# A change to a kernel

A Trainium2 kernel in Tile. Each change is traced through the code before it is run; then its result is given, and at the end why.

## The inputs

From the reference program:

~~~python
D_MODEL = 1024
BATCH = 1
SEQ = 1024
DEPTH = 2
CTX_LEN = 256
GRID_W = 64
Q_BLOCK = 128
ROPE_THETA = 10000.0
NORM_EPS = 1e-6
N_MIXERS = 2
GQA_HEADS = 16
GQA_KV_HEADS = 4
GQA_GROUP = GQA_HEADS // GQA_KV_HEADS
GQA_HEAD_DIM = 64
GQA_WIDTH = GQA_HEADS * GQA_HEAD_DIM
GQA_KV_WIDTH = GQA_KV_HEADS * GQA_HEAD_DIM
GQA_IN_COLS = 2 * GQA_KV_WIDTH + 2 * GQA_WIDTH
GQA_CTX_COLS = 2 * GQA_KV_WIDTH
MLA_HEADS = 16
MLA_NOPE = 64
MLA_ROPE = 32
MLA_V = 64
MLA_Q_LORA = 384
MLA_KV_LORA = 256
MLA_WIDTH = MLA_HEADS * MLA_V
MLA_CTX_COLS = MLA_KV_LORA + MLA_ROPE
MLA_IN_COLS = MLA_CTX_COLS + MLA_Q_LORA + MLA_WIDTH
kernel_name = "hybrid_gqa_mla_diffusion_block"
_drawn_inputs = setup_inputs
def setup_inputs(seed: int = 0) -> dict:
    key = jax.random.key(seed)
    ks = jax.random.split(key, 24)
    D = D_MODEL
    return {
        "x": _normal(ks[0], (BATCH, SEQ, D), 1.0),
        "c": _normal(ks[1], (BATCH, D), 1.0),
        "ctx": _normal(ks[2], (BATCH, CTX_LEN, D), 1.0),
        "c_ctx": _normal(ks[3], (D,), 1.0),
        "l0_w_mod": _normal(ks[4], (D, 3 * D), 0.5 * D ** -0.5),
        "l0_b_mod": _normal(ks[5], (3 * D,), 0.01),
        "l0_norm": _gain(ks[6], D),
        "l0_w_in": _normal(ks[7], (D, GQA_IN_COLS), D ** -0.5),
        "l0_q_norm": _gain(ks[8], GQA_HEAD_DIM),
        "l0_k_norm": _gain(ks[9], GQA_HEAD_DIM),
        "l0_w_out": _normal(ks[10], (GQA_WIDTH, D), GQA_WIDTH ** -0.5),
        "l1_w_mod": _normal(ks[11], (D, 3 * D), 0.5 * D ** -0.5),
        "l1_b_mod": _normal(ks[12], (3 * D,), 0.01),
        "l1_norm": _gain(ks[13], D),
        "l1_w_in": _normal(ks[14], (D, MLA_IN_COLS), D ** -0.5),
        "l1_kv_a_norm": _gain(ks[15], MLA_KV_LORA),
        "l1_w_kv_b": _normal(ks[16], (MLA_KV_LORA, MLA_HEADS * (MLA_NOPE + MLA_V)), MLA_KV_LORA ** -0.5),
        "l1_q_a_norm": _gain(ks[17], MLA_Q_LORA),
        "l1_w_q_b": _normal(ks[18], (MLA_Q_LORA, MLA_HEADS * (MLA_NOPE + MLA_ROPE)), MLA_Q_LORA ** -0.5),
        "l1_q_norm": _gain(ks[19], MLA_NOPE + MLA_ROPE),
        "l1_k_nope_norm": _gain(ks[20], MLA_NOPE),
        "l1_k_rope_norm": _gain(ks[21], MLA_ROPE),
        "l1_w_out": _normal(ks[22], (MLA_WIDTH, D), MLA_WIDTH ** -0.5),
    }
def setup_inputs(seed=0):
    import zlib
    import numpy as np
    out = dict(_drawn_inputs(seed))
    spreads = {}
    factors = {'ctx': 8.0,
     'c_ctx': 3.369,
     'l0_b_mod': 8.0,
     'l0_norm': 8.0,
     'l0_q_norm': 8.0,
     'l0_k_norm': 8.0,
     'l1_b_mod': 8.0,
     'l1_norm': 8.0,
     'l1_kv_a_norm': 8.0,
     'l1_q_a_norm': 8.0,
     'l1_w_q_b': 4.025,
     'l1_q_norm': 8.0,
     'l1_k_nope_norm': 8.0,
     'l1_k_rope_norm': 21.726}
    for name, (base, spread) in spreads.items():
        noise = np.random.default_rng([zlib.crc32(name.encode()), seed]).standard_normal(out[name].shape)
        drawn = base * np.exp(spread * noise) if base else spread * noise
        out[name] = __import__('jax').numpy.asarray(drawn.astype(out[name].dtype))
    for name, factor in factors.items():
        out[name] = (out[name] * factor).astype(out[name].dtype)
    return out
~~~

## The kernel

This version passes the check below. Parts that the changes do not touch are left out, as marked.

~~~python
from contextlib import ExitStack
import numpy as np
import concourse.bass as bass
import concourse.tile as tile
from concourse import mybir
from concourse.masks import make_identity
from concourse._compat import with_exitstack
F32 = mybir.dt.float32
F32R = mybir.dt.float32r
BF16 = mybir.dt.bfloat16
AF = mybir.ActivationFunctionType
ALU = mybir.AluOpType
AX = mybir.AxisListType
PSUM = bass.MemoryType.PSUM
DRAM = bass.MemoryType.DRAM
P = 128
D = 1024
KT = D // P
NL = 1024
NC = 256
NT = NL + NC
TL = NL // P
TT = NT // P
EPS = 1e-6
HALF = 512
def raw(ap):
    return ap.bitcast(F32)
@with_exitstack
def hybrid_kernel(ctx: ExitStack, tc: tile.TileContext, ins: dict, out: bass.AP, dbg=None):
    nc = tc.nc
    pe, act, dve, pool, sp = nc.tensor, nc.scalar, nc.vector, nc.gpsimd, nc.sync
    x_in = ins["x"][0]
    ctx_in = ins["ctx"][0]
# ... lines 34 to 40 stand in the diff
    pool.memset(mhalf, -0.5)
    x1d = dram.tile([NT, D], F32, name="x1d")
    gated = [dram.tile([2, D], F32, name=f"gated{i}") for i in range(2)]
    q0h = dram.tile([8, P, NT], F32, name="q0h")
    q0l = dram.tile([8, P, NT], F32, name="q0l")
    k0h = dram.tile([2, P, NT], F32, name="k0h")
# ... lines 47 to 56 left out
    sgd = [dram.tile([8, P, NT], F32, name="sgd0"), dram.tile([8, P, NL], F32, name="sgd1")]
    od = [dram.tile([8, P, NT], F32, name="od0"), dram.tile([8, P, NL], F32, name="od1")]
# ... lines 59 to 61 left out
    def mm3(ps, lh, ll, rh, rl, ks, first=True, last=True):
        ks = list(ks)
# ... lines 64 to 67 left out
    def staged(items, *stages):
        items = list(items)
        held = {}
        for t in range(len(items) + len(stages) - 1):
            for j, stage in enumerate(stages):
                i = t - j
                if 0 <= i < len(items):
                    held[i] = stage(items[i], held.get(i))
    def rstd_of(small, ss, n, tag):
        w = ss.shape[-1]
        ms = small.tile([P, w], F32, name=tag + "_ms", tag=tag + "_ms")
        dve.tensor_scalar(ms, ss, 1.0 / n, EPS, op0=ALU.mult, op1=ALU.add)
        rs = small.tile([P, w], F32, name=tag + "_rs", tag=tag + "_rs")
        pool.tensor_tensor(rs, ms, mhalf[:, :w], op=ALU.pow)
        return rs
    def ring_pair(dtype=F32R):
# ... lines 84 to 90 stand in the diff
        src = w[:, c0:c0 + cols].rearrange("(k p) n -> p k n", p=P)
        wid = min(cols, 1024)
        step = max(1, 1024 // cols)
        for k in range(0, kt, step):
            for c in range(0, cols, wid):
                n = min(step, kt - k)
                r = rawp.tile([P, 1024], F32, name="wraw", tag="wraw")
# ... lines 98 to 105 stand in the diff
    colsT = const.tile([P, 2, 32], F32, name="colsT")
# ... lines 107 to 145 stand in the diff
                sp.dma_start(brow[r:r + 1, :], ins[f"l{l}_b_mod"][2 * D:].rearrange("(o n) -> o n", o=1))
            pg = ps_mod.tile([4, 1024], F32, name="pg", tag="pm")[:2, :]
            for n in range(2):
                ns = slice(n * 512, (n + 1) * 512)
                pe.matmul(pg[:, ns], lhsT=fold, rhs=row[:, ns], start=True, stop=True)
# ... lines 151 to 153 left out
        t = ps_tp.tile([P, 512], F32, name="tp", tag="tp")
# ... lines 155 to 157 left out
        bias = colsT[:, l, 8 * sec:8 * sec + 8].unsqueeze(2).broadcast_to([P, KT, 2])
        if sec == 0:
            dve.tensor_tensor(Bv[l], tv, bias, op=ALU.add)
        else:
            nw = colsT[:, l, 24:32].unsqueeze(2).broadcast_to([P, KT, 2])
# ... lines 163 to 182 stand in the diff
        for k2 in range(KT // 2):
            t = ps_tp.tile([P, 512], F32, name="tp", tag="tp")
            for kk in range(2):
                for j in range(2):
                    k = 2 * k2 + kk
                    pe.transpose(t[:, kk * 256 + j * P: kk * 256 + (j + 1) * P], xs[j][:, k * P:(k + 1) * P], ident)
            h = tmpp.tile([P, 512], F32, name="hmod", tag="w512")
            for kk in range(2):
                k = 2 * k2 + kk
                dve.tensor_scalar(h[:, kk * 256:(kk + 1) * 256], t[:, kk * 256:(kk + 1) * 256],
                                  A[l][:, k, cond:cond + 1], Bv[l][:, k, cond:cond + 1], op0=ALU.mult, op1=ALU.add)
# ... lines 194 to 200 stand in the diff
        return (lambda k: hh[:, k, cs]), (lambda k: hl[:, k, cs])
    def alloc_hT(stl, stc, l):
        lat = stl.enter_context(tc.tile_pool(name=f"hlat{l}", bufs=1, reuse_waits="tile"))
        cxt = stc.enter_context(tc.tile_pool(name=f"hctx{l}", bufs=1, reuse_waits="tile"))
        return ((lat.tile([P, KT, NL], F32R, name="hh"), lat.tile([P, KT, NL], F32R, name="hl")),
                (cxt.tile([P, KT, NC], F32R, name="hhc"), cxt.tile([P, KT, NC], F32R, name="hlc")))
    def gate_slice(l, c, m, s0, n, w, hT, ps_mm, wk):
        hh, hl = hT[0 if s0 < NL else 1]
        hs = slice(s0 % NL, s0 % NL + n)
        ms = slice(m * P, (m + 1) * P)
        ps = ps_mm.tile([P, 512], F32, name="mm", tag="mm")
        mm3(ps[:, :n], lambda k: w[0][:, k, ms], lambda k: w[1][:, k, ms],
            lambda k: hh[:, k, hs], lambda k: hl[:, k, hs], range(KT))
        th = wk.tile([P, 512], F32, name="gth", tag="w512")
        act.activation(th[:, :n], ps[:, :n], AF.Tanh, scale=0.5)
        dve.scalar_tensor_tensor(th[:, :n], th[:, :n], 1.0, ps[:, :n], op0=ALU.add, op1=ALU.mult)
        sp.dma_start(sgd[l][4 * c + m, :, s0:s0 + n], th[:, :n])
    class Attention:
        def __init__(self, l, units, ops):
            self.l, self.units, self.ops = l, units, ops
            self.state = {}
            self.maxq, self.mainq = [], []
            for u in units:
                ms = [("lat", i) for i in range(8)] if u["kind"] == "lat" else []
                ms += [("ctx", 0), ("ctx", 1)]
# ... lines 226 to 247 stand in the diff
                vs = {}
                for kt in u["kts"]:
                    a = self.vp.tile([P, self.ops["vw"]], F32R, name="vh", tag="vh")
                    b = self.vp.tile([P, self.ops["vw"]], F32R, name="vl", tag="vl")
                    sp.dma_start(raw(a), vdh[self.l][u["vg"], kt])
# ... lines 253 to 297 left out
            ps = self.ps_s.tile([P, 1024], F32, name="st", tag="st")
# ... lines 299 to 310 left out
        def do_av(self, u, kt, ph, pl):
# ... lines 312 to 316 left out
            vh, vl = s["v"][kt]
            for src, v, f, e in ((ph, vh, True, False), (ph, vl, False, False), (pl, vh, False, True)):
                for n in range(2):
                    c0 = u["vcol"][n]
                    pe.matmul(s["av"][n], lhsT=v[:, c0:c0 + P], rhs=src[:, n * 512:(n + 1) * 512],
# ... lines 322 to 387 stand in the diff
                sp.dma_start(gb[cond], gated[l][cond:cond + 1, :].broadcast_to([P, D]))
            xt = xp.tile([P, D], F32, name="xt", tag="xt")
# ... lines 390 to 401 stand in the diff
                mm3(ys[n], lambda k: oh[:, k, :], lambda k: ol[:, k, :],
                    lambda k: wh[:, k, :], lambda k: wl[:, k, :], ks, first, last)
        def add(tt, t):
            oh, ol, xt, ys = t
            cond = 0 if tt < TL else 1
            for n in range(2):
# ... lines 408 to 416 stand in the diff
            mult(ready[tt], range(KT - 1, KT), False, True)
# ... lines 418 to 423 stand in the diff
    st0 = ExitStack()
    stP = ExitStack()
    ps_mm = stP.enter_context(tc.tile_pool(name="psmm0", bufs=3, space=PSUM, reuse_waits="tile"))
    stT = ExitStack()
    ps_tp = stT.enter_context(tc.tile_pool(name="pstp0", bufs=3, space=PSUM, reuse_waits="tile"))
    ps_mod = stT.enter_context(tc.tile_pool(name="psmod0", bufs=1, space=PSUM, reuse_waits="tile"))
    right = dict(side="right", reuse_waits="tile")
# ... lines 431 to 437 stand in the diff
    xs_all = {}
    def load_pair(pair):
        xs_all[pair] = []
        for j in range(2):
            tt = 2 * pair + j
            xt = xp.tile([P, D], F32, name="xt", tag="xt")
            src = x_in[tt * P:(tt + 1) * P, :] if tt < TL else ctx_in[(tt - TL) * P:(tt - TL + 1) * P, :]
            sp.dma_start(xt, src)
# ... lines 446 to 483 stand in the diff
        sq = wk.tile([P, 512], F32, name="sq", tag="w512")
        act.activation(sq[:, :n], ps, AF.Square)
        ss = small.tile([P, 8], F32, name="hss", tag="hss")
        dve.reduce_sum(ss[:, :nh], sq[:, :n].rearrange("p (h d) -> p h d", d=64), axis=AX.X)
        rs = rstd_of(small, ss[:, :nh], 64, f"h{nh}")
        pv = ps.rearrange("p (h d) -> p h d", d=64)
        t1 = wk.tile([P, 512], F32, name="t1", tag="w512")
        t1v = t1[:, :n].rearrange("p (h d) -> p h d", d=64)
        if tt < TL:
            dve.tensor_tensor(t1v, pv, cw[:, tt, :].unsqueeze(1).broadcast_to([P, nh, 64]), op=ALU.mult)
            t2 = wk.tile([P, 512], F32, name="t2", tag="w512")
            p5 = ps.rearrange("p (h a s d) -> p h a s d", a=2, s=2, d=16)
            o5 = t2[:, :n].rearrange("p (h a s d) -> p h a s d", a=2, s=2, d=16)
            sv = sw[:, tt, :].rearrange("p (a s d) -> p a s d", a=2, s=2)
            for s_ in range(2):
                dve.tensor_tensor(o5[:, :, :, s_, :], p5[:, :, :, 1 - s_, :],
                                  sv[:, :, s_, :].unsqueeze(1).broadcast_to([P, nh, 2, 16]), op=ALU.mult)
            pool.tensor_add(t1[:, :n], t1[:, :n], t2[:, :n])
        else:
            dve.tensor_tensor(t1v, pv, w.unsqueeze(1).broadcast_to([P, nh, 64]), op=ALU.mult)
        dve.tensor_tensor(t1v, t1v, rs.unsqueeze(2).broadcast_to([P, nh, 64]), op=ALU.mult)
        return t1
    def head_store(qn, nh, tt, dst_h, dst_l, pair0):
        tp = ps_tp.tile([P, 512], F32, name="tp", tag="tp")
        npair = nh // 2
        for j in range(npair):
            pe.transpose(tp[:, j * P:(j + 1) * P], qn[:, j * P:(j + 1) * P], ident)
        th = sg2.tile([P, 4, P], F32R, name="th", tag="th")
        tl = sg2.tile([P, 4, P], F32R, name="tl", tag="tl")
        split(th[:, :npair, :], tl[:, :npair, :], tp[:, :npair * P].rearrange("p (a n) -> p a n", n=P))
        cs = slice(tt * P, (tt + 1) * P)
        sp.dma_start(dst_h[pair0:pair0 + npair, :, cs].rearrange("a p n -> p a n"), raw(th[:, :npair, :]))
        sp.dma_start(dst_l[pair0:pair0 + npair, :, cs].rearrange("a p n -> p a n"), raw(tl[:, :npair, :]))
    def proj_tile(tt, w, cols):
        ps = ps_mm.tile([P, 512], F32, name="mm", tag="mm")
        lh, ll = h_cols(hT, tt)
        mm3(ps[:, :cols], lh, ll, lambda k: w[0][:, k, :], lambda k: w[1][:, k, :], range(KT))
        return ps
    vsth = tab.tile([P, 4, 3, 64], F32R, name="vsth")
# ... lines 523 to 529 stand in the diff
        ps = proj_tile(tt, wkv, 512)
        kn = head_norm(ps[:, :256], 4, tt, tabs["k"])
        split(vsth[:, :, 1, :], vstl[:, :, 1, :], ps[:, 256:512].rearrange("p (h d) -> p h d", d=64))
        sp.dma_start(vdh[0][:, tt].rearrange("g p n -> p g n"), raw(vsth).rearrange("p g a b -> p g (a b)"))
        sp.dma_start(vdl[0][:, tt].rearrange("g p n -> p g n"), raw(vstl).rearrange("p g a b -> p g (a b)"))
        if tt % 2 == 0 and tt + 2 < TT:
# ... lines 536 to 556 stand in the diff
        r = slice(64 * (g % 2), 64 * (g % 2) + 64)
        lat = u["kind"] == "lat"
        if at.kcache.get("g") != g:
            KA = kp.tile([P, NT], F32R, name="KA", tag="KA")
            KB = kp.tile([65, NT], F32R, name="KB", tag="KB")
            ks = slice(0 if lat else NL, NT)
# ... lines 563 to 585 left out
        return dict(KA=KA, KB=KB, QA=QA, QB=QB, mq=QA, mk=KA, crow=QB[64:65, :])
    def l0_scores(s, kt):
        ks = slice(kt * P, (kt + 1) * P)
# ... lines 589 to 597 left out
    for g in (3, 0, 1, 2):
        units.append(dict(kind="ctx", g=g, vg=g, vcol=(64, 0), kts=[8, 9]))
    def gate_path(l, c, w, hT, nt, ps_mm, wk):
        for m in range(4):
            for s0 in range(0, nt, 512):
# ... lines 603 to 626 stand in the diff
        gp = st.enter_context(tc.tile_pool(name="gp0", bufs=1, **right))
# ... lines 628 to 637 stand in the diff
                sp.dma_start(x1d[tt * P:(tt + 1) * P, :], xt)
            norm_rows(xt, small)
            xs_of.setdefault(tt // 2, []).append(xt)
            if tt % 2 == 0:
# ... lines 642 to 651 stand in the diff
        mm3(ps[:, :cols], lh, ll, lambda k: w[0][:, k, :], lambda k: w[1][:, k, :], range(KT))
        return ps
    def bcast(tab, name, n):
        t = tab.tile([P, n], F32, name="bc_" + name)
        sp.dma_start(t, ins[name].rearrange("(o d) -> o d", o=1).broadcast_to([P, n]))
# ... lines 657 to 664 left out
        tab = st.enter_context(tc.tile_pool(name="tab1a", bufs=1, **right))
        wk = st.enter_context(tc.tile_pool(name="wk1b", bufs=6, **right))
        sg2 = st.enter_context(tc.tile_pool(name="stg1a", bufs=2, **right))
        latp = st.enter_context(tc.tile_pool(name="latp1a", bufs=3, **right))
        small = st.enter_context(tc.tile_pool(name="sml1b", bufs=3, **right))
# ... lines 670 to 709 left out
            tp = ps_tp.tile([P, 512], F32, name="tp", tag="tp")
# ... lines 711 to 751 left out
                tp = ps_tp.tile([P, 512], F32, name="tp", tag="tp")
                for j in range(4):
                    pe.transpose(tp[:, j * P:(j + 1) * P], kn[:, j * P:(j + 1) * P], ident)
                th = sg2.tile([P, 4, P], F32R, name="th", tag="th")
# ... lines 756 to 778 left out
        return dict(KH=KH, KL=KL, QH=QH, QL=QL, mq=QH[0:96, :], mk=KH[0:96, :], crow=QH[96:97, :])
    def l1_scores(s, kt):
        ks = slice(kt * P, (kt + 1) * P)
# ... lines 782 to 785 left out
    for p_ in range(8):
        ps_ = {}
        for par in range(2):
            h = 2 * p_ + par
            units.append(dict(kind="lat", h=h, pair=p_, pairst=ps_, par=par, vg=h // 4,
                              vcol=(192 * (h % 4 // 2) + 64 * par,) * 2, kts=list(range(TT))))
# ... lines 792 to 800 stand in the diff
        latp = st.enter_context(tc.tile_pool(name="latp1b", bufs=3, **right))
        small = st.enter_context(tc.tile_pool(name="sml1c", bufs=3, **right))
        w_qa = bcast(tab, "l1_q_a_norm", 384)
        w_q = bcast(tab, "l1_q_norm", 96)
        cosB, sinB = rope_tables(tab)
# ... lines 806 to 827 left out
            tp = ps_tp.tile([P, 512], F32, name="tp", tag="tp")
# ... lines 829 to 836 left out
        def q_expand(item, _):
# ... lines 838 to 844 left out
            for q4 in range(2):
# ... lines 846 to 857 left out
                dve.tensor_tensor(t1v, pv, cwq[:, tt, :].unsqueeze(1).broadcast_to([P, 4, 96]), op=ALU.mult)
                t2 = small.tile([P, 4, 2, 2, 8], F32, name="qt2", tag="qt2")
                p5 = pv[:, :, 64:96].rearrange("p h (a s d) -> p h a s d", a=2, s=2)
                sv = swq[:, tt, :].rearrange("p (a s d) -> p a s d", a=2, s=2)
                for s_ in range(2):
# ... lines 863 to 869 stand in the diff
            w, c, tt = item
            cs = slice(tt * P, (tt + 1) * P)
            for q4 in range(2):
                h0 = 8 * c + 4 * q4
                tp = ps_tp.tile([P, 512], F32, name="tp", tag="tp")
                for j in range(4):
                    pe.transpose(tp[:96, j * P:(j + 1) * P], held[q4][:, j * 96:(j + 1) * 96], ident)
                th = sg2.tile([P, 4, P], F32R, name="th", tag="th")
                tl = sg2.tile([P, 4, P], F32R, name="tl", tag="tl")
                split(th[:96], tl[:96], tp[:96, :].rearrange("p (a n) -> p a n", n=P))
                sp.dma_start(q1h[h0:h0 + 4, :, cs].rearrange("a p n -> p a n"), raw(th[:96]))
                sp.dma_start(q1l[h0:h0 + 4, :, cs].rearrange("a p n -> p a n"), raw(tl[:96]))
# ... lines 882 to 917 stand in the diff
def _rope(rot_dim):
    f = np.float32
    row = np.repeat(np.arange(NL // 64, dtype=f), 64)
    col = np.tile(np.arange(64, dtype=f), NL // 64)
    axis = rot_dim // 2
# ... lines 923 to 943 left out
~~~

## The check

Each version is built for the chip and then run in the instruction-level simulator with its race detector on. The run must end, and the outputs must be finite and agree with the reference within bounds. A version can fail by a data race, a semaphore race, a deadlock, NaN or inf, wrong values, a read of memory that it has not written, or a refusal by the build. The simulator fills memory that was never written with NaN and refuses most reads of bytes that still belong to an earlier tile. Tile gives a tile its slot at its first write; tiles of one tag take their slots in the order in which the code first writes them, while other ready work may be reordered; a deadlock over slots is found when the kernel is built.

## Change 1, to the kernel above

~~~diff
--- before.py
+++ after.py
@@ -34,7 +34,8 @@
     const = ctx.enter_context(tc.tile_pool(name="const", bufs=1))
     dram = ctx.enter_context(tc.tile_pool(name="dram", bufs=1, space=DRAM))
     ring = ctx.enter_context(tc.tile_pool(name="ring", bufs=2))
-    rawp = ctx.enter_context(tc.tile_pool(name="raw", bufs=2))
+    rawp = ctx.enter_context(tc.tile_pool(name="raw", bufs=3))
+    sm_pool = ctx.enter_context(tc.tile_pool(name="sm", bufs=3))
     ident = const.tile([P, P], F32, name="ident")
     make_identity(nc, ident)
     mhalf = const.tile([P, 8], F32, name="mhalf")
@@ -84,7 +85,12 @@
         a = ring.tile([P, 4096], dtype, name="wa", tag="wa")
         b = ring.tile([P, 4096], dtype, name="wb", tag="wb")
         return a, b
-    def load_weight(w, kt, c0, cols):
+    lo_turn = [0]
+    def sub_any(lo, a, b, share):
+        lo_turn[0] += 1
+        eng = dve if share and lo_turn[0] % share == 0 else pool
+        eng.tensor_sub(lo, a, b)
+    def load_weight(w, kt, c0, cols, share=2):
         a, b = ring_pair()
         wh = a[:, : kt * cols].rearrange("p (k n) -> p k n", n=cols)
         wl = b[:, : kt * cols].rearrange("p (k n) -> p k n", n=cols)
@@ -98,8 +104,9 @@
                 rv = r[:, : n * wid].rearrange("p (k n) -> p k n", n=wid)
                 ks, cs = slice(k, k + n), slice(c, c + wid)
                 sp.dma_start(rv, src[:, ks, cs])
-                act.copy(wh[:, ks, cs], rv)
-                pool.tensor_sub(wl[:, ks, cs], rv, raw(wh[:, ks, cs]))
+                for j in range(n):
+                    act.copy(wh[:, k + j, cs], rv[:, j, :])
+                    sub_any(wl[:, k + j, cs], rv[:, j, :], raw(wh[:, k + j, cs]), share)
         return wh, wl
     s4 = const.tile([P, KT, 4], F32R, name="s4")
     fold = const.tile([4, 2], F32, name="fold")
@@ -107,39 +114,49 @@
     A = [const.tile([P, KT, 2], F32, name=f"A{i}") for i in range(2)]
     Bv = [const.tile([P, KT, 2], F32, name=f"B{i}") for i in range(2)]
     def cond_setup(sb, ps):
-        rows = sb.tile([P, 1024], F32, name="condrows", tag="xt")[:80, :P]
-        sp.dma_start(rows[64:72, :], ins["c"][0].rearrange("(a p) -> a p", p=P))
-        sp.dma_start(rows[72:80, :], ins["c_ctx"].rearrange("(a p) -> a p", p=P))
-        for l in range(2):
-            sp.dma_start(rows[32 * l:32 * l + 24, :], ins[f"l{l}_b_mod"].rearrange("(a p) -> a p", p=P))
-            sp.dma_start(rows[32 * l + 24:32 * l + 32, :], ins[f"l{l}_norm"].rearrange("(a p) -> a p", p=P))
+        rows = sb.tile([P, 1024], F32, name="condrows", tag="xt")[:16, :P]
+        sp.dma_start(rows[0:8, :], ins["c"][0].rearrange("(a p) -> a p", p=P))
+        sp.dma_start(rows[8:16, :], ins["c_ctx"].rearrange("(a p) -> a p", p=P))
         dve.tensor_add(fold, ident[0:4, 0:2], ident[0:4, 2:4])
-        t = ps.tile([P, 512], F32, name="tp", tag="tp")
-        pe.transpose(t[:, :80], rows, ident[:80, :80])
-        dve.tensor_copy(colsT, t[:, :64].rearrange("p (l j) -> p l j", l=2))
+        t = ps.tile([P, 512], F32, name="tp", tag="tp")[:, :16]
+        pe.transpose(t, rows, ident[:16, :16])
         th = const.tile([P, 16], F32, name="condth")
-        act.activation(th, t[:, 64:80], AF.Tanh, scale=0.5)
+        act.activation(th, t, AF.Tanh, scale=0.5)
         u = const.tile([P, 16], F32, name="condu")
-        dve.scalar_tensor_tensor(u, th, 1.0, t[:, 64:80], op0=ALU.add, op1=ALU.mult)
+        dve.scalar_tensor_tensor(u, th, 1.0, t, op0=ALU.add, op1=ALU.mult)
         dve.tensor_scalar(u, u, 0.5, None, op0=ALU.mult)
         uv = u.rearrange("p (j k) -> p k j", k=KT)
         dve.tensor_copy(s4[:, :, 0:2], uv)
         dve.tensor_sub(s4[:, :, 2:4], uv, raw(s4[:, :, 0:2]))
-    def mod_section(l, sec, tiles, sb, ps_mod, ps_tp, lo_eng):
+    def cols_setup(sb, ps):
+        rows = sb.tile([P, 1024], F32, name="colrows", tag="xt")[:64, :P]
+        for l in range(2):
+            sp.dma_start(rows[32 * l:32 * l + 24, :], ins[f"l{l}_b_mod"].rearrange("(a p) -> a p", p=P))
+            sp.dma_start(rows[32 * l + 24:32 * l + 32, :], ins[f"l{l}_norm"].rearrange("(a p) -> a p", p=P))
+        t = ps.tile([P, 512], F32, name="tp", tag="tp")[:, :64]
+        pe.transpose(t, rows, ident[:64, :64])
+        dve.tensor_copy(colsT, t.rearrange("p (l j) -> p l j", l=2))
+    def mod_section(l, sec, tiles, sb, ps_mod, ps_tp, share):
         pm = ps_mod.tile([4, 1024], F32, name="pm", tag="pm")
         w = ins[f"l{l}_w_mod"]
         for k in range(KT):
-            r, hi, lo = tiles(k)
-            sp.dma_start(r, w[k * P:(k + 1) * P, sec * D:(sec + 1) * D])
-            act.copy(hi, r)
-            lo_eng.tensor_sub(lo, r, raw(hi))
-            for src in (hi, lo):
-                for n in range(2):
-                    ns = slice(n * 512, (n + 1) * 512)
-                    pe.matmul(pm[:, ns], lhsT=s4[:, k, :], rhs=src[:, ns],
-                              start=(k == 0 and src is hi), stop=(k == KT - 1 and src is lo))
+            c0 = 0
+            while c0 < D:
+                r, hi, lo = tiles()
+                wid = r.shape[1]
+                sp.dma_start(r, w[k * P:(k + 1) * P, sec * D + c0:sec * D + c0 + wid])
+                act.copy(hi, r)
+                sub_any(lo, r, raw(hi), share)
+                for src in (hi, lo):
+                    for n in range(0, wid, 512):
+                        pe.matmul(pm[:, c0 + n:c0 + n + 512], lhsT=s4[:, k, :], rhs=src[:, n:n + 512],
+                                  start=(k == 0 and src is hi), stop=(k == KT - 1 and src is lo))
+                c0 += wid
+                yield
         row = sb.tile([P, 1024], F32, name="modrow", tag="xt")[:4, :]
-        act.copy(row, pm)
+        for n in range(2):
+            ns = slice(n * 512, (n + 1) * 512)
+            (act.copy if n else dve.tensor_copy)(row[:, ns], pm[:, ns])
         if sec == 2:
             brow = sb.tile([P, 1024], F32, name="modbrow", tag="xt")[:2, :]
             for r in range(2):
@@ -163,20 +180,20 @@
             s1 = const.tile([P, KT, 2], F32, name="mods1", tag="mods1")
             dve.tensor_tensor(s1, tv, bias, op=ALU.add)
             dve.scalar_tensor_tensor(A[l], s1, 1.0, nw, op0=ALU.add, op1=ALU.mult)
-    def mod_in_ring(l, sec, sb, ps_mod, ps_tp):
-        a, b = ring_pair()
-        def tiles(k):
-            r = rawp.tile([P, 1024], F32, name="wraw", tag="wraw")
-            ns = slice((k % 4) * 1024, (k % 4 + 1) * 1024)
-            return r, a[:, ns], b[:, ns]
-        mod_section(l, sec, tiles, sb, ps_mod, ps_tp, pool)
+    def mod_sections(which, *args):
+        for l, sec in which:
+            yield from mod_section(l, sec, *args)
+            yield
+    def drain(gen):
+        for _ in gen:
+            pass
     def norm_rows(xt, small):
         junk = small.tile([P, D], BF16, name="junk", tag="junk", bufs=1)
         ss = small.tile([P, 1], F32, name="xss", tag="xss")
         act.activation(junk, xt, AF.Square, accum_out=ss)
         rs = rstd_of(small, ss, D, "x")
         dve.tensor_scalar(xt, xt, rs, None, op0=ALU.mult)
-    def modulate(l, pair, xs, hT, ps_tp, tmpp):
+    def modulate(l, pair, xs, hT, ps_tp, tmpp, share=2):
         cond = 1 if pair == 4 else 0
         hh, hl = hT[cond]
         cs = slice(0, 256) if cond else slice(pair * 256, pair * 256 + 256)
@@ -194,7 +211,7 @@
             hv = h.rearrange("p (k n) -> p k n", k=2)
             hi = hh[:, 2 * k2:2 * k2 + 2, cs]
             act.copy(hi, hv)
-            pool.tensor_sub(hl[:, 2 * k2:2 * k2 + 2, cs], hv, raw(hi))
+            sub_any(hl[:, 2 * k2:2 * k2 + 2, cs], hv, raw(hi), share)
     def h_cols(hT, tt):
         hh, hl = hT[0 if tt < TL else 1]
         cs = slice((tt % TL) * P, (tt % TL + 1) * P)
@@ -226,22 +243,24 @@
                 self.maxq += [(u, m, i == 0, i == len(ms) - 1) for i, m in enumerate(ms)]
                 self.mainq += [(u, kt) for kt in u["kts"]]
             self.mi = 0
+            self.step = 0
+            self.deferred = []
             self.vcache = {}
             self.kcache = {}
+            self.sm = sm_pool
         def open_early(self, st):
             l = self.l
             self.kp = st.enter_context(tc.tile_pool(name=f"kp{l}", bufs=2, side="right", reuse_waits="tile"))
             self.qp = st.enter_context(tc.tile_pool(name=f"qp{l}", bufs=self.ops["qbufs"], side="right", reuse_waits="tile"))
-            self.sm = st.enter_context(tc.tile_pool(name=f"sm{l}", bufs=3, side="right", reuse_waits="tile"))
             self.ps_m = st.enter_context(tc.tile_pool(name=f"psm{l}", bufs=1, space=PSUM, side="right", reuse_waits="tile"))
-        def open_late(self, st):
+        def open_late(self, st, stp):
             l = self.l
-            self.vp = st.enter_context(tc.tile_pool(name=f"vp{l}", bufs=self.ops["vbufs"], reuse_waits="tile"))
-            self.pp = st.enter_context(tc.tile_pool(name=f"pp{l}", bufs=3, reuse_waits="tile"))
             self.op = st.enter_context(tc.tile_pool(name=f"op{l}", bufs=2, reuse_waits="tile"))
+            self.vp = stp.enter_context(tc.tile_pool(name=f"vp{l}", bufs=self.ops["vbufs"], reuse_waits="tile"))
+            self.pp = stp.enter_context(tc.tile_pool(name=f"pp{l}", bufs=3, reuse_waits="tile"))
             self.rd = st.enter_context(tc.tile_pool(name=f"rd{l}", bufs=4, space=DRAM))
-            self.ps_s = st.enter_context(tc.tile_pool(name=f"pss{l}", bufs=2, space=PSUM, reuse_waits="tile"))
-            self.ps_o = st.enter_context(tc.tile_pool(name=f"pso{l}", bufs=2, space=PSUM, reuse_waits="tile"))
+            self.ps_s = stp.enter_context(tc.tile_pool(name=f"pss{l}", bufs=2, space=PSUM, reuse_waits="tile"))
+            self.ps_o = stp.enter_context(tc.tile_pool(name=f"pso{l}", bufs=2, space=PSUM, reuse_waits="tile"))
         def load_v(self, u):
             key = (u["vg"], len(u["kts"]))
             if key not in self.vcache:
@@ -322,66 +341,90 @@
                               start=first and f, stop=last and e)
             if last:
                 self.finish(u)
+        def later(self, *stages):
+            for gap, fn in stages:
+                self.deferred.append((self.step + gap, fn))
+        def run_deferred(self, upto):
+            due = sorted((d for d in self.deferred if d[0] <= upto), key=lambda d: d[0])
+            self.deferred = [d for d in self.deferred if d[0] > upto]
+            for d in due:
+                d[1]()
         def finish(self, u):
             l, op, sm = self.l, self.op, self.sm
-            s = self.state[id(u)]
-            o = op.tile([P, 1024], F32, name="os", tag="os", bufs=3)
+            s = self.state.pop(id(u))
+            lat = u["kind"] == "lat"
+            o = op.tile([P, 1024], F32, name="os", tag="os")
             for n in range(2):
                 act.copy(o[:, n * 512:(n + 1) * 512], s["av"][n])
             cs = sm.tile([P, 8], F32, name="cs", tag="cs")
-            cr = sm.tile([P, 8], F32, name="cr", tag="cr")
-            rrow = self.rd.tile([1, 1024], F32, name="rrow", tag="rrow")
-            if u["kind"] == "lat":
+            if lat:
                 par, ps_ = u["par"], u["pairst"]
                 sr = 64 if par == 0 else 0
+                sl = slice(0, 64) if par == 0 else slice(64, 128)
                 sp.dma_start(cs, o[sr:sr + 1, :])
-                dve.reciprocal(cr, cs)
-                sp.dma_start(rrow.rearrange("o (a b) -> (o a) b", a=P), cr)
                 if par == 0:
                     ps_["rb"] = op.tile([P, 1024], F32, name="rb", tag="rb")
                     ps_["sg"] = op.tile([P, 1024], F32, name="sg", tag="sg")
                     sp.dma_start(ps_["sg"], sgd[l][u["pair"], :, :NL])
                 rb, sg = ps_["rb"], ps_["sg"]
-                sl = slice(0, 64) if par == 0 else slice(64, 128)
-                sp.dma_start(rb[sl, :], rrow.broadcast_to([64, 1024]))
-                pool.tensor_mul(rb[sl, :], rb[sl, :], sg[sl, :])
-                pool.tensor_mul(o[sl, :], o[sl, :], rb[sl, :])
-                sp.dma_start(od[l][u["pair"], sl, :NL], o[sl, :])
             else:
+                g = u["g"]
                 sp.dma_start(cs[0:64, :], o[64:65, 0:512])
                 sp.dma_start(cs[64:128, :], o[0:1, 512:1024])
+                rb = op.tile([P, 1024], F32, name="rb", tag="rb")
+                sg = op.tile([P, 1024], F32, name="sg", tag="sg")
+                sp.dma_start(sg[:, :512].rearrange("p (a n) -> p a n", a=2),
+                             sgd[l][2 * g:2 * g + 2, :, NL:].rearrange("a p n -> p a n"))
+            rrow = self.rd.tile([1, 1024], F32, name="rrow", tag="rrow")
+            def invert():
+                cr = sm.tile([P, 8], F32, name="cr", tag="cr")
                 dve.reciprocal(cr, cs)
                 sp.dma_start(rrow.rearrange("o (a b) -> (o a) b", a=P), cr)
-                rb = op.tile([P, 1024], F32, name="rb", tag="rb")
-                sg = op.tile([P, 1024], F32, name="sg", tag="sg")
-                g = u["g"]
-                sp.dma_start(sg[:, :512].rearrange("p (a n) -> p a n", a=2),
-                             sgd[l][2 * g:2 * g + 2, :, NL:].rearrange("a p n -> p a n"))
-                for h in range(2):
-                    sl = slice(64 * h, 64 * h + 64)
-                    sp.dma_start(rb[sl, :512], rrow[:, h * 512:(h + 1) * 512].broadcast_to([64, 512]))
-                pool.tensor_mul(rb[:, :512], rb[:, :512], sg[:, :512])
-                for h in range(2):
-                    sl = slice(64 * h, 64 * h + 64)
-                    ov = o[sl, h * 512:(h + 1) * 512]
-                    pool.tensor_mul(ov, ov, rb[sl, :512])
-                    sp.dma_start(od[l][2 * g:2 * g + 2, sl, NL:].rearrange("a p n -> p a n"),
-                                 ov.rearrange("p (a n) -> p a n", a=2))
+            def spread():
+                if lat:
+                    sp.dma_start(rb[sl, :], rrow.broadcast_to([64, 1024]))
+                else:
+                    for h in range(2):
+                        sp.dma_start(rb[64 * h:64 * h + 64, :512],
+                                     rrow[:, h * 512:(h + 1) * 512].broadcast_to([64, 512]))
+            def scale():
+                if lat:
+                    pool.tensor_mul(rb[sl, :], rb[sl, :], sg[sl, :])
+                    pool.tensor_mul(o[sl, :], o[sl, :], rb[sl, :])
+                else:
+                    pool.tensor_mul(rb[:, :512], rb[:, :512], sg[:, :512])
+                    for h in range(2):
+                        hs = slice(64 * h, 64 * h + 64)
+                        ov = o[hs, h * 512:(h + 1) * 512]
+                        pool.tensor_mul(ov, ov, rb[hs, :512])
+            def store():
+                if lat:
+                    sp.dma_start(od[l][u["pair"], sl, :NL], o[sl, :])
+                else:
+                    for h in range(2):
+                        hs = slice(64 * h, 64 * h + 64)
+                        sp.dma_start(od[l][2 * g:2 * g + 2, hs, NL:].rearrange("a p n -> p a n"),
+                                     o[hs, h * 512:(h + 1) * 512].rearrange("p (a n) -> p a n", a=2))
+            self.later((1, invert), (2, spread), (3, scale), (5, store))
         def run(self, lead):
             prev = None
             for i, (u, kt) in enumerate(self.mainq):
+                self.step = i
                 if kt == u["kts"][0]:
                     self.load_v(u)
                 p = self.do_scores(u, kt)
                 self.advance(i + 1 + lead)
                 if prev is not None:
                     self.do_av(*prev)
+                self.run_deferred(i)
                 prev = (u, kt, *p)
+            self.step += 1
             self.do_av(*prev)
-    def out_proj(l, ws, resid, sink, nt, op, xp, gp, ps_y, together):
+        def flush(self):
+            self.run_deferred(1 << 30)
+    def out_proj(l, ws, resid, sink, nt, op, xp, gp, ps_y, together, started):
         gb = {}
         def load(tt):
-            cs = slice(tt * P, (tt + 1) * P)
             cond = 0 if tt < TL else 1
             if cond not in gb:
                 gb[cond] = gp.tile([P, D], F32, name="gb", tag="gb")
@@ -390,12 +433,14 @@
             sp.dma_start(xt, resid(tt))
             oh = op.tile([P, KT, P], F32R, name="oh", tag="oh")
             ol = op.tile([P, KT, P], F32R, name="ol", tag="ol")
-            for ks in (slice(0, KT - 1), slice(KT - 1, KT)):
-                sp.dma_start(raw(ol[:, ks, :]), od[l][ks, :, cs].rearrange("k p n -> p k n"))
-                act.copy(oh[:, ks, :], raw(ol[:, ks, :]))
-                dve.tensor_sub(ol[:, ks, :], raw(ol[:, ks, :]), raw(oh[:, ks, :]))
             ys = [ps_y.tile([P, 512], F32, name="y", tag="mm") for _ in range(2)]
             return oh, ol, xt, ys
+        def load_o(tt, t, ks):
+            oh, ol = t[:2]
+            cs = slice(tt * P, (tt + 1) * P)
+            sp.dma_start(raw(ol[:, ks, :]), od[l][ks, :, cs].rearrange("k p n -> p k n"))
+            act.copy(oh[:, ks, :], raw(ol[:, ks, :]))
+            dve.tensor_sub(ol[:, ks, :], raw(ol[:, ks, :]), raw(oh[:, ks, :]))
         def mult(t, ks, first, last):
             oh, ol, xt, ys = t
             for n, (wh, wl) in enumerate(ws):
@@ -408,9 +453,14 @@
                 ns = slice(n * 512, (n + 1) * 512)
                 yt = op.tile([P, 512], F32, name="yt", tag="yt")
                 dve.tensor_mul(yt, ys[n], gb[cond][:, ns])
-                pool.tensor_add(xt[:, ns], xt[:, ns], yt)
+                (dve if n else pool).tensor_add(xt[:, ns], xt[:, ns], yt)
             return xt
         ready = [load(tt) for tt in range(together)]
+        for tt, t in enumerate(ready):
+            load_o(tt, t, slice(0, KT - 1))
+        started()
+        for tt, t in enumerate(ready):
+            load_o(tt, t, slice(KT - 1, KT))
         for t in ready:
             mult(t, range(KT - 1), True, False)
         for tt in range(together):
@@ -418,6 +468,7 @@
             sink(tt, add(tt, ready[tt]))
         for tt in range(together, nt):
             t = load(tt)
+            load_o(tt, t, slice(0, KT))
             mult(t, range(KT), True, True)
             sink(tt, add(tt, t))
     w_in0 = ins["l0_w_in"]
@@ -431,7 +482,7 @@
     stR = ExitStack()
     tab = stR.enter_context(tc.tile_pool(name="tab0", bufs=1, **right))
     xp = stR.enter_context(tc.tile_pool(name="xp0", bufs=4, **right))
-    wk = stR.enter_context(tc.tile_pool(name="wk0", bufs=6, **right))
+    wk = stR.enter_context(tc.tile_pool(name="wk0", bufs=5, **right))
     sg2 = stR.enter_context(tc.tile_pool(name="stg0", bufs=2, **right))
     small = stR.enter_context(tc.tile_pool(name="sml0", bufs=3, **right))
     cond_setup(xp, ps_tp)
@@ -446,38 +497,39 @@
             norm_rows(xt, small)
             xs_all[pair].append(xt)
     with tc.tile_pool(name="modw", bufs=1, reuse_waits="tile") as mp:
-        def mod_tiles(k):
+        def mod_tiles():
             return (mp.tile([P, 1024], F32, name="mraw", tag="mraw", bufs=8),
                     mp.tile([P, 1024], F32R, name="mhi", tag="mhi", bufs=4),
                     mp.tile([P, 1024], F32R, name="mlo", tag="mlo", bufs=4))
-        mod_section(0, 0, mod_tiles, xp, ps_mod, ps_tp, dve)
-        mod_section(0, 1, mod_tiles, xp, ps_mod, ps_tp, dve)
+        gen = mod_section(0, 0, mod_tiles, xp, ps_mod, ps_tp, 1)
+        for _ in range(KT - 1):
+            next(gen)
+        cols_setup(xp, ps_tp)
+        drain(gen)
+        gen = mod_section(0, 1, mod_tiles, xp, ps_mod, ps_tp, 1)
+        for _ in range(4):
+            next(gen)
         load_pair(0)
+        drain(gen)
     hT = alloc_hT(st0, st0, 0)
     wkv = load_weight(w_in0, KT, 0, 512)
-    cosT = tab.tile([P, TL, 64], F32, name="cosT")
-    sinT = tab.tile([P, TL, 64], F32, name="sinT")
-    sp.dma_start(cosT, ins["rope_cos0"].rearrange("(t p) d -> p t d", p=P))
-    sp.dma_start(sinT, ins["rope_sin0"].rearrange("(t p) d -> p t d", p=P))
-    tabs = {}
-    for nm in ("k", "q"):
-        w = tab.tile([P, 64], F32, name=f"w_{nm}")
+    modulate(0, 0, xs_all[0], hT, ps_tp, wk, 1)
+    def rope_gain(nm, tp_):
+        cw = tp_.tile([P, TL, 64], F32, name=f"cw_{nm}")
+        sw = tp_.tile([P, TL, 64], F32, name=f"sw_{nm}")
+        w = tp_.tile([P, 64], F32, name=f"w_{nm}")
+        sp.dma_start(cw, ins["rope_cos0"].rearrange("(t p) d -> p t d", p=P))
+        sp.dma_start(sw, ins["rope_sin0"].rearrange("(t p) d -> p t d", p=P))
         sp.dma_start(w, ins[f"l0_{nm}_norm"].rearrange("(o d) -> o d", o=1).broadcast_to([P, 64]))
-        if nm == "q":
-            cw, sw = cosT, sinT
-        else:
-            cw = tab.tile([P, TL, 64], F32, name=f"cw_{nm}")
-            sw = tab.tile([P, TL, 64], F32, name=f"sw_{nm}")
-        tabs[nm] = (cw, sw, w)
-    for nm in ("k", "q"):
-        cw, sw, w = tabs[nm]
-        pool.tensor_mul(cw, cosT, w.unsqueeze(1).broadcast_to([P, TL, 64]))
+        pool.tensor_mul(cw, cw, w.unsqueeze(1).broadcast_to([P, TL, 64]))
         for h in range(2):
             for s_ in range(2):
                 o_ = h * 32 + s_ * 16
                 i_ = h * 32 + (1 - s_) * 16
-                pool.tensor_mul(sw[:, :, o_:o_ + 16], sinT[:, :, o_:o_ + 16],
+                pool.tensor_mul(sw[:, :, o_:o_ + 16], sw[:, :, o_:o_ + 16],
                                 w[:, i_:i_ + 16].unsqueeze(1).broadcast_to([P, TL, 16]))
+        return cw, sw, w
+    tabs = {"k": rope_gain("k", tab)}
     def head_norm(ps, nh, tt, tabset):
         cw, sw, w = tabset
         n = nh * 64
@@ -523,7 +575,6 @@
     vstl = tab.tile([P, 4, 3, 64], F32R, name="vstl")
     pool.memset(raw(vsth), 2.0)
     pool.memset(raw(vstl), 0.0)
-    modulate(0, 0, xs_all[0], hT, ps_tp, wk)
     def kv_stage(tt, _):
         if tt % 2 == 0 and tt + 2 < TT:
             load_pair(tt // 2 + 1)
@@ -536,21 +587,35 @@
             modulate(0, tt // 2 + 1, xs_all[tt // 2 + 1], hT, ps_tp, wk)
         return kn
     staged(range(TT), kv_stage, lambda tt, kn: head_store(kn, 4, tt, k0h, k0l, 0))
+    wq0 = load_weight(w_in0, KT, 512, 512)
+    stR.close()
+    stR = ExitStack()
+    tabs["q"] = rope_gain("q", stR.enter_context(tc.tile_pool(name="tabq0", bufs=1, **right)))
+    wk = stR.enter_context(tc.tile_pool(name="wk0q", bufs=7, **right))
+    sg2 = stR.enter_context(tc.tile_pool(name="stg0q", bufs=2, **right))
+    small = stR.enter_context(tc.tile_pool(name="sml0q", bufs=3, **right))
+    mp = stR.enter_context(tc.tile_pool(name="modw2", bufs=2, **right))
+    xp = stR.enter_context(tc.tile_pool(name="modx", bufs=2, **right))
+    def mod_tiles2():
+        return (mp.tile([P, 512], F32, name="mraw", tag="mraw"),
+                mp.tile([P, 512], F32R, name="mhi", tag="mhi"),
+                mp.tile([P, 512], F32R, name="mlo", tag="mlo"))
+    mods = mod_sections(((0, 2), (1, 0), (1, 1), (1, 2)), mod_tiles2, xp, ps_mod, ps_tp, 2)
     def q_chunk(c, w):
-        staged(range(TT), lambda tt, _: head_norm(proj_tile(tt, w, 512), 8, tt, tabs["q"]),
-               lambda tt, qn: head_store(qn, 8, tt, q0h, q0l, 4 * c))
-    wq0 = load_weight(w_in0, KT, 512, 512)
-    mod_in_ring(0, 2, xp, ps_mod, ps_tp)
+        def first(tt, _):
+            r = head_norm(proj_tile(tt, w, 512), 8, tt, tabs["q"])
+            for _ in range(4):
+                next(mods, None)
+            return r
+        staged(range(TT), first, lambda tt, qn: head_store(qn, 8, tt, q0h, q0l, 4 * c))
     q_chunk(0, wq0)
     wq1 = load_weight(w_in0, KT, 1024, 512)
-    mod_in_ring(1, 0, xp, ps_mod, ps_tp)
     q_chunk(1, wq1)
+    drain(mods)
     wg0 = load_weight(w_in0, KT, 1536, 512)
-    mod_in_ring(1, 1, xp, ps_mod, ps_tp)
-    wg1 = load_weight(w_in0, KT, 2048, 512)
-    mod_in_ring(1, 2, xp, ps_mod, ps_tp)
     stR.close()
     stT.close()
+    wg1 = load_weight(w_in0, KT, 2048, 512)
     def l0_load(u, at):
         qp, kp = at.qp, at.kp
         g = u["g"]
@@ -603,24 +668,26 @@
                 gate_slice(l, c, m, s0, min(512, nt - s0), w, hT, ps_mm, wk)
     at = Attention(0, units, dict(scale=0.125, load=l0_load, scores=l0_scores, qbufs=3, vbufs=13, vw=192))
     stE = ExitStack()
+    with tc.tile_pool(name="wkg0a", bufs=4, **right) as wkg:
+        gate_path(0, 0, wg0, hT, NT, ps_mm, wkg)
     at.open_early(stE)
-    with tc.tile_pool(name="wkg0", bufs=4, **right) as wkg:
-        gate_path(0, 0, wg0, hT, NT, ps_mm, wkg)
+    with tc.tile_pool(name="wkg0b", bufs=2, **right) as wkg:
         at.advance(12)
         gate_path(0, 1, wg1, hT, NT, ps_mm, wkg)
     stP.close()
     st0.close()
-    wo = [load_weight(ins["l0_w_out"], KT, 512 * n, 512) for n in range(2)]
-    with ExitStack() as stL:
-        at.open_late(stL)
-        at.run(12)
+    wo = [load_weight(ins["l0_w_out"], KT, 512 * n, 512, 0) for n in range(2)]
+    stL, stLP = ExitStack(), ExitStack()
+    at.open_late(stL, stLP)
+    at.run(12)
+    stLP.close()
     stE.close()
     w_in1 = ins["l1_w_in"]
     stl, stc, stP = ExitStack(), ExitStack(), ExitStack()
-    hT = alloc_hT(stl, stc, 1)
-    ps_mm = stP.enter_context(tc.tile_pool(name="psmm1", bufs=4, space=PSUM, reuse_waits="tile"))
     stT = ExitStack()
-    ps_tp = stT.enter_context(tc.tile_pool(name="pstp1", bufs=4, space=PSUM, reuse_waits="tile"))
+    rpsum = dict(space=PSUM, reuse_waits="tile")
+    ps_mm = stP.enter_context(tc.tile_pool(name="psmm1", bufs=4, **rpsum))
+    ps_tp = stT.enter_context(tc.tile_pool(name="pstp1", bufs=4, **rpsum))
     with ExitStack() as st:
         op = st.enter_context(tc.tile_pool(name="opp0", bufs=2, **right))
         xp = st.enter_context(tc.tile_pool(name="xpp0", bufs=4, **right))
@@ -628,10 +695,11 @@
         wk = st.enter_context(tc.tile_pool(name="wk1a", bufs=3, **right))
         small = st.enter_context(tc.tile_pool(name="sml1a", bufs=3, **right))
         hold = []
+        hT1 = []
         def flush(upto):
             while len(hold) >= upto and hold:
                 pair, xs = hold.pop(0)
-                modulate(1, pair, xs, hT, ps_tp, wk)
+                modulate(1, pair, xs, hT1[0], ps_tp, wk)
         xs_of = {}
         def sink0(tt, xt):
             if tt < TL:
@@ -642,10 +710,15 @@
                 flush(1)
             else:
                 hold.append((tt // 2, xs_of[tt // 2]))
+        def started0():
+            at.flush()
+            stL.close()
+            hT1.append(alloc_hT(stl, stc, 1))
         def resid0(tt):
             return x_in[tt * P:(tt + 1) * P, :] if tt < TL else ctx_in[(tt - TL) * P:(tt - TL + 1) * P, :]
-        out_proj(0, wo, resid0, sink0, TT, op, xp, gp, ps_mm, 1)
+        out_proj(0, wo, resid0, sink0, TT, op, xp, gp, ps_mm, 1, started0)
         flush(1)
+    hT = hT1[0]
     def proj1(tt, w, cols):
         ps = ps_mm.tile([P, 512], F32, name="mm", tag="mm")
         lh, ll = h_cols(hT, tt)
@@ -792,9 +865,6 @@
     at = Attention(1, units, dict(scale=float(96 ** -0.5), load=l1_load, scores=l1_scores, qbufs=2, vbufs=12, vw=384))
     stE = ExitStack()
     with ExitStack() as st:
-        KQ_EARLY = True
-        stE.enter_context(ExitStack())
-        at.open_sb = None
         tab = st.enter_context(tc.tile_pool(name="tab1b", bufs=1, **right))
         wk = st.enter_context(tc.tile_pool(name="wk1c", bufs=6, **right))
         sg2 = st.enter_context(tc.tile_pool(name="stg1b", bufs=2, **right))
@@ -863,7 +933,7 @@
                     dve.tensor_tensor(t2[:, :, :, s_, :], p5[:, :, :, 1 - s_, :],
                                       sv[:, :, s_, :].unsqueeze(1).broadcast_to([P, 4, 2, 8]), op=ALU.mult)
                 pool.tensor_add(t1v[:, :, 64:96], t1v[:, :, 64:96], t2.rearrange("p h a s d -> p h (a s d)"))
-                pool.tensor_tensor(t1v, t1v, rs.unsqueeze(2).broadcast_to([P, 4, 96]), op=ALU.mult)
+                dve.tensor_tensor(t1v, t1v, rs.unsqueeze(2).broadcast_to([P, 4, 96]), op=ALU.mult)
                 held.append(t1)
             return held
         def q_store(item, held):
@@ -882,36 +952,43 @@
         wqb = load_weight(ins["l1_w_q_b"], 3, 0, 768)
         wg = load_weight(w_in1, KT, 672, 512)
         slices = [(m, s0) for m in range(4) for s0 in (0, 512)]
-        def gate_step(item, _=None):
-            tt = item[2]
-            m, s0 = slices[tt]
-            gate_slice(1, 0, m, s0, 512, wg, hT, ps_mm, wk)
-            return _
-        staged([(wqb, 0, tt) for tt in range(TL)], q_expand, gate_step, q_store)
+        def gate_step(c, w, n):
+            def step(item, held):
+                if item[2] < n:
+                    m, s0 = slices[item[2]]
+                    gate_slice(1, c, m, s0, 512, w, hT, ps_mm, wk)
+                return held
+            return step
+        staged([(wqb, 0, tt) for tt in range(TL)], q_expand, gate_step(0, wg, 8), q_store)
         wqb1 = load_weight(ins["l1_w_q_b"], 3, 768, 768)
         wg1 = load_weight(w_in1, KT, 1184, 512)
-        staged([(wqb1, 1, tt) for tt in range(TL)], q_expand, q_store)
+        staged([(wqb1, 1, tt) for tt in range(TL)], q_expand, gate_step(1, wg1, 4), q_store)
     stT.close()
     at.open_early(stE)
     with tc.tile_pool(name="wkg1", bufs=4, **right) as wkg:
         at.advance(6)
-        gate_path(1, 1, wg1, hT, NL, ps_mm, wkg)
+        for m, s0 in slices[4:]:
+            gate_slice(1, 1, m, s0, 512, wg1, hT, ps_mm, wkg)
         at.advance(11)
     stP.close()
     stl.close()
-    wo = [load_weight(ins["l1_w_out"], KT, 512 * n, 512) for n in range(2)]
-    with ExitStack() as stL:
-        at.open_late(stL)
-        at.run(11)
+    wo = [load_weight(ins["l1_w_out"], KT, 512 * n, 512, 0) for n in range(2)]
+    stL, stLP = ExitStack(), ExitStack()
+    at.open_late(stL, stLP)
+    at.run(11)
+    stLP.close()
     stE.close()
     with ExitStack() as st:
         op = st.enter_context(tc.tile_pool(name="opp1", bufs=3, **right))
         xp = st.enter_context(tc.tile_pool(name="xpp1", bufs=3, **right))
         gp = st.enter_context(tc.tile_pool(name="gp1", bufs=1, **right))
-        ps_y = st.enter_context(tc.tile_pool(name="psy1", bufs=6, space=PSUM, reuse_waits="tile"))
+        ps_y = st.enter_context(tc.tile_pool(name="psy1", bufs=6, **rpsum))
         def sink1(tt, xt):
             sp.dma_start(out[0, tt * P:(tt + 1) * P, :], xt)
-        out_proj(1, wo, lambda tt: x1d[tt * P:(tt + 1) * P, :], sink1, TL, op, xp, gp, ps_y, 3)
+        def started1():
+            at.flush()
+            stL.close()
+        out_proj(1, wo, lambda tt: x1d[tt * P:(tt + 1) * P, :], sink1, TL, op, xp, gp, ps_y, 3, started1)
 _INS = ["x", "c", "ctx", "c_ctx", "l0_w_mod", "l0_b_mod", "l0_norm", "l0_w_in", "l0_q_norm", "l0_k_norm", "l0_w_out",
         "l1_w_mod", "l1_b_mod", "l1_norm", "l1_w_in", "l1_kv_a_norm", "l1_w_kv_b", "l1_q_a_norm", "l1_w_q_b",
         "l1_q_norm", "l1_k_nope_norm", "l1_k_rope_norm", "l1_w_out"]
~~~

### Trace

1. Hunks in order.
 - `rawp` goes from 2 to 3 slots and a global `sm_pool` appears.
 - `sub_any` alternates `dve` and `pool`. `load_weight` copies one k row at a time.
 - `cond_setup` is split, with `cols_setup` new. `mod_section` becomes a generator over chunks of width `wid`. `mod_in_ring` goes.
 - `modulate` takes `share`.
 - `Attention` gets `step`, `deferred`, two stacks and a staged `finish`; tag `os` has 2 slots where it had 3.
 - `out_proj` gets `load_o` and `started`.
 - `wk0` goes from 6 to 5. The modw blocks, `rope_gain`, the q phase with its own pools, gate pools `wkg0a/b`, `hT1`, `started0/1` and `gate_step` follow. One `pool` multiply moves to `dve`.

2. Does `load_weight` still cover every element? With cols=512, `step`=2 and `rv` is [P, 2, 512]. For k=0, j=0,1 write wh rows 0,1; for k=6 they write rows 6,7. With cols=768, step=1 and n=1. All operands of `eng.tensor_sub` are SBUF tiles starting at partition 0, legal on both engines. With share=0 the expression `share and ...` is 0, so `pool` is taken and no modulo by zero runs.

3. Condition columns. `rows[:16]` has rows 0-7 and 8-15 written by two DMAs before the transpose with `ident[:16, :16]`. `u` keeps the order (j k). `colsT` is now written by `cols_setup`. Who reads it first? `bias = colsT[...]`, in the tail of section (0,0). The generator receives 7 `next` calls, then `cols_setup(xp, ps_tp)`, then `drain`, which runs k=7 and the tail. The write precedes the read.

4. Accumulation in `pm`. With wid=1024 there is one chunk per k, at columns 0 and 512. With wid=512, c0=0 and 512, each a separate bank of `pm`. Each bank sees `start` at k=0 with `hi` and `stop` at k=7 with `lo`. The Trainium skill says `first_mm` clears only the bank holding the output; matmuls of `proj_tile` interleave between the chunks but land in `mm` banks. Both groups stay intact.

5. Are all sections finished? Each has 16 yields plus one from `mod_sections`, 68 in all; `q_chunk` calls `next` 4·10·2 = 80 times, and `drain(mods)` follows. `stT.close()` comes after, so `ps_mod` and `ps_tp` are alive throughout. `modx` has 2 slots: section 2 visibly needs `row` and `brow`. Lines 151-153 are hidden; nothing printed asks for a third.

6. Rebinding. `head_norm` and `head_store` read `wk`, `small` and `sg2` when called; the new pools are bound before `q_chunk(0, wq0)`. `load_pair` reads `xp`, but its last call is in the kv stage. `tabs["k"]` is not used after `stR.close()`. `rope_gain` multiplies in place: for h, s_ the block [o_, o_+16) of `sw` is read and written once with `w[i_]`, four disjoint blocks, the same product as before.

7. `wk0` with 5 slots: can `w512` jam? At an even tick `t1` of tt-1 waits for its store, `t1` of tt is held as well, and four `hmod` tiles come before that store. The `tp` order puts the store's tile behind modulate's four. Two tiles are held, so three remain for `hmod`, each freed by its own `sub_any`. Slots come from a free pool, so modulate runs through and the store follows. No cycle.

8. Ring order is now wkv, wq0, wq1, wg0, wg1: each pair waits for the user two before it, and `wg1` waits for `q_chunk(1)`, which is issued earlier. This closes.

9. Deferred `finish`. For lat units (10 steps each) at step i: `invert` i+1, `spread` i+2, `scale` i+3, `store` i+5; all are done before i+10. Ctx units have 2 steps. With 168 entries in layer 0, the last lat unit finishes at 160, ctx units at 162, 164, 166 and 168 (after the loop).
 Does `os` with 2 slots deadlock? The third tile (164) needs the 160 slot, whose `store` is traced at 165; at 166 it needs the store of 167; at 168 it needs the store due at 169, traced in `flush`.
 Each awaited store needs only its own `scale` (163, 165, 167), and none of those needs the blocked `act.copy`. Ready work may pass it, so the slot frees.

10. Tags `sg` and `rb` with 2 slots: `sg` at 166 needs the tile scaled at 165; `rb` at flush step 168 needs the one scaled at 165. `rb` is first written in `spread`, half by half, and `scale` reads the same half. `cs` has three slots and is read one step later.

11. Closures: `sl`, `par` and `ps_` exist only for lat, `g` only for ctx, and `spread`, `scale` and `store` each branch on `lat`. `self.state.pop` follows the last matmul of that unit; `do_av` is not called on it again.

12. Closing order. `stLP` frees vp, pp, ps_s and ps_o; the copies out of `s["av"]` are already traced. `op` and `rd` stay until `started`, which flushes before `stL.close()`. On the left `op` was opened before vp and pp, so stack order holds. `hT1` is filled in `started0`, and `modulate(1, ...)` is first called from `sink0`, after `started()`.

13. Does `load_o` read `od` before its store is traced? Layer 0, tt=0, pairs 0-6, columns 0-127: lat stores end at 165 within the loop; the flushed ctx stores write columns NL onward, read from tt=8. Layer 1: pair 6 stores at 145; pair 7's second half (finish at 160) is flushed by `started1` before slice(7, 8) is loaded. Ordered by trace.

14. Space. Gate phase of layer 0: raw +4 KiB, `wkg0b` −4 KiB, so the sum equals the passing one. Out-projection of layer 0 in bytes: ring 65536, raw 12288, hT 81920, opp0 20480, xpp0 16384, gp0 4096, wk1a 6144, small about 2336, which is 209184; visible const about 1408 gives 210592. The Trainium skill gives about 208 KiB usable, leaving about 2,200 for `sm`. `cs` and `cr` take 192; its other tags are hidden. The passing gate phase, by the same count 210304 without `sm`, shows it is at most about 2,500. Tight, but `sm` likely fits.
 kv phase: tables shrink by 4.25 KiB and `wk0` by 2 KiB against +4 KiB for `raw` and the now global `sm`. PSUM is 3+3+2 banks, later 4+4 after `ps_m` is closed.

15. `gate_step`: first pass covers c=0, 8 slices; second pass c=1, slices 0-3; `slices[4:]` follow in `wkg1`. All 16 writes to `sgd[1]` precede attention. It returns `held`, so `q_store` receives its tiles.

16. Weighing: no certain fault appears. The riskiest new access is the deferred `store` to `od` beside early `load_o`, closed by `started()` before `load_o(tt, t, slice(KT - 1, KT))`. Residual risks are the `os` slot wait and the layer 0 out-projection space. The forecast is a pass.

Verdict before the run: it passes the check (chance of passing: 80 in 100).

### Result

The version passed the check.

## Why change 1 passed

A near version produced NaN or inf:

~~~text
NonfiniteError: od1_97 has 8192 nan elements, 50%
~~~

From that version to this one:

~~~diff
--- before.py
+++ after.py
@@ -426,5 +426,4 @@
         gb = {}
         def load(tt):
-            cs = slice(tt * P, (tt + 1) * P)
             cond = 0 if tt < TL else 1
             if cond not in gb:
@@ -435,10 +434,12 @@
             oh = op.tile([P, KT, P], F32R, name="oh", tag="oh")
             ol = op.tile([P, KT, P], F32R, name="ol", tag="ol")
-            for ks in (slice(0, KT - 1), slice(KT - 1, KT)):
-                sp.dma_start(raw(ol[:, ks, :]), od[l][ks, :, cs].rearrange("k p n -> p k n"))
-                act.copy(oh[:, ks, :], raw(ol[:, ks, :]))
-                dve.tensor_sub(ol[:, ks, :], raw(ol[:, ks, :]), raw(oh[:, ks, :]))
             ys = [ps_y.tile([P, 512], F32, name="y", tag="mm") for _ in range(2)]
             return oh, ol, xt, ys
+        def load_o(tt, t, ks):
+            oh, ol = t[:2]
+            cs = slice(tt * P, (tt + 1) * P)
+            sp.dma_start(raw(ol[:, ks, :]), od[l][ks, :, cs].rearrange("k p n -> p k n"))
+            act.copy(oh[:, ks, :], raw(ol[:, ks, :]))
+            dve.tensor_sub(ol[:, ks, :], raw(ol[:, ks, :]), raw(oh[:, ks, :]))
         def mult(t, ks, first, last):
             oh, ol, xt, ys = t
@@ -456,5 +457,9 @@
             return xt
         ready = [load(tt) for tt in range(together)]
+        for tt, t in enumerate(ready):
+            load_o(tt, t, slice(0, KT - 1))
         started()
+        for tt, t in enumerate(ready):
+            load_o(tt, t, slice(KT - 1, KT))
         for t in ready:
             mult(t, range(KT - 1), True, False)
@@ -464,4 +469,5 @@
         for tt in range(together, nt):
             t = load(tt)
+            load_o(tt, t, slice(0, KT))
             mult(t, range(KT), True, True)
             sink(tt, add(tt, t))
~~~

The easiest place to break was the now deferred write of `od`. `finish` only queues `(5, store)` through `self.later`, so the last units' stores are traced in `at.flush()`, which stands inside `started0` and `started1`. Any read of what those stores write must be traced after `started()`.

In layer 1 the second half of the last pair finishes at the end of the lat steps; its store is due after the loop, so only the flush emits it. This version reads `slice(0, KT - 1)` before `started()` and `slice(KT - 1, KT)` after it; the first seven k rows were stored inside `run`.

The near version read both slices inside `load`, ahead of `started()`. Its message fits: `od1` is the name that the code gives the layer 1 `od` tile, and 8192 elements at 50% means a block of 16384 = 128 × 128, one k row of one tile. Half of it, 64 partitions, is the `sl` half of the second head in the pair. Tile orders accesses as traced, so a read traced before its write gets unwritten DRAM, which the simulator fills with NaN. That rule comes from the code, the message and the check's text.

On a chip. No chip run of this version is shown, and a pass in the simulator leaves that open.

The trace in hindsight. The forecast was right. Step 13 decided it: it placed the flushed half of pair 7 before `slice(7, 8)` is loaded, exactly what the near version's NaN shows to matter. Step 9's entry count recounts: 16 lat units of 10 steps plus 4 ctx units of 2 make 168. Step 5's count too: 4 × 17 = 68 against 80 calls. Steps 5 and 14 rested partly on left-out lines: the tail of `mod_section`, and the other tags of `sm`. The pass settles, for the build and simulator, the doubts over the two `os` slots and over space; how near the limit stays open.

To carry over. When a DRAM store is moved into a deferred callback, find where the last callbacks are flushed and check that every read of the rows that those last callbacks store, slice by slice, is traced after that flush.
